# A change to a kernel

A Trainium2 kernel in raw Bass for eight cores. Each change is traced through the code before it is run; then its result is given, and at the end why.

## The inputs

From the reference program:

~~~python
D_MODEL = 1024
BATCH = 8
SEQ = 4096
DEPTH = 1
MEM_LEN = 256
HG_HEADS = 4
HG_KEY_DIM = 128
HG_VAL_DIM = 128
HG_KW = HG_HEADS * HG_KEY_DIM
HG_VW = HG_HEADS * HG_VAL_DIM
HG_CHUNK = 64
ATT_Q_HEADS = 8
ATT_KV_HEADS = 2
ATT_GROUP = ATT_Q_HEADS // ATT_KV_HEADS
ATT_HEAD_DIM = 64
ATT_QW = ATT_Q_HEADS * ATT_HEAD_DIM
ATT_KVW = ATT_KV_HEADS * ATT_HEAD_DIM
WINDOW = 128
ATT_BLOCK = 128
ROPE_THETA = 500000.0
ROT_DIM = ATT_HEAD_DIM // 4
MEM_HEADS = 4
MEM_HEAD_DIM = D_MODEL // MEM_HEADS
D_FF = 2816
CONV_WIDTH = 3
NORM_EPS = 1e-6
IN_SPLITS = (HG_KW, HG_KW, HG_KW, HG_VW, HG_VW, ATT_QW, ATT_KVW, ATT_KVW, D_MODEL, D_MODEL)
IN_COLS = sum(IN_SPLITS)
SPLIT_IDX = [int(c) for c in np.cumsum(IN_SPLITS)[:-1]]
def setup_inputs(seed: int = 0) -> dict:
    key = jax.random.key(seed)
    ks = jax.random.split(key, 24)
    def nrm(k, shape, scale):
        return jax.random.normal(k, shape, jnp.float32) * scale
    def gain(k, shape):
        return 1.0 + 0.02 * jax.random.normal(k, shape, jnp.float32)
    L, D = DEPTH, D_MODEL
    return {
        'x': nrm(ks[0], (BATCH, SEQ, D), 1.0),
        'mem': nrm(ks[1], (BATCH, MEM_LEN, D), 1.0),
        'positions': jnp.broadcast_to(jnp.arange(SEQ, dtype=jnp.int32), (BATCH, SEQ)),
        'norm_mix': gain(ks[2], (L, D)),
        'w_in': nrm(ks[3], (L, D, IN_COLS), D ** -0.5),
        'lower_bounds': nrm(ks[4], (2, L + 1, HG_KW), 0.5),
        'hg_norm': gain(ks[5], (L, HG_VW)),
        'attn_sink': nrm(ks[6], (L, ATT_Q_HEADS), 0.5),
        'w_br_rec': nrm(ks[7], (L, HG_VW, D), HG_VW ** -0.5),
        'w_br_att': nrm(ks[8], (L, ATT_QW, D), ATT_QW ** -0.5),
        'w_mix_out': nrm(ks[9], (L, D, D), D ** -0.5),
        'norm_mem': gain(ks[10], (L, D)),
        'norm_mem_kv': gain(ks[11], (L, D)),
        'w_mem_q': nrm(ks[12], (L, D, D), D ** -0.5),
        'w_mem_kv': nrm(ks[13], (L, D, 2 * D), D ** -0.5),
        'w_mem_o': nrm(ks[14], (L, D, D), D ** -0.5),
        'norm_ffn': gain(ks[15], (L, D)),
        'w_up': nrm(ks[16], (L, D, 2 * D_FF), D ** -0.5),
        'conv_w': nrm(ks[17], (L, CONV_WIDTH, D_FF), CONV_WIDTH ** -0.5),
        'conv_b': nrm(ks[18], (L, D_FF), 0.01),
        'w_down': nrm(ks[19], (L, D_FF, D), D_FF ** -0.5),
        'final_norm': gain(ks[20], (D,)),
    }
~~~

## The kernel

This version passes the check below. Parts that the changes do not touch are left out, as marked.

~~~python
import numpy as np
import concourse.bass as bass
import concourse.mybir as mybir
from concourse.bass_utils import run_bass_kernel_spmd
F32 = mybir.dt.float32
BF16 = mybir.dt.bfloat16
I32 = mybir.dt.int32
AF = mybir.ActivationFunctionType
ALU = mybir.AluOpType
D = 1024
KC = 8
T = 512
# ... lines 13 to 17 left out
DFF = 2816
JF = DFF // 128
# ... lines 20 to 28 left out
RING_A = [("fzf", 2), ("q", 4), ("gr", 2), ("mg", 12), ("wo", 4), ("mq", 4), ("mo", 4)]
RING_B = [("up", 22), ("dn", 11)]
GROUPS = [("fzf", "q", "gr"), ("mg", "wo"), ("mq", "mo"), ("up",), ("dn",)]
def wall_index():
# ... lines 33 to 40 left out
    for g, names in enumerate(GROUPS):
# ... lines 42 to 46 left out
        bounds.append(off)
# ... lines 48 to 60 left out
def build_wall(inp):
    w_in = inp["w_in"][0]
    segs = []
    def add(arr):
        segs.append(arr.reshape(128, -1))
# ... lines 66 to 81 left out
    wba = inp["w_br_att"][0].reshape(2, 4, 64, D).transpose(1, 0, 2, 3).reshape(512, D)
# ... lines 83 to 109 left out
def build_consts():
# ... lines 111 to 121 left out
        if r < 16:
            invf[pp, 0] = inv_freq[r % 8]
            phase_s[pp, 0] = np.pi if r < 8 else 0.0
    key = p[:, None]
    q = np.arange(128)[None, :]
    ones = np.ones((128, 128))
    arrs = [chunk & (s <= t), chunk & (s >= t), m01, invf, phase_c, phase_s,
            np.eye(128), ones / D, ones / 128, ones, key >= q, key <= q]
    return np.ascontiguousarray(np.concatenate([np.asarray(a, np.float32) for a in arrs], axis=1))
def offsets(table):
    index = {}
    off = 0
    for name, n in table:
        index[name] = (off, n)
        off += n
    return index, off
class Lane:
    def __init__(self, eng):
        self.e = eng
        self.passed = {}
    def wait_ge(self, sem, n):
        if n > self.passed.get(sem, 0):
            self.e.wait_ge(sem, n)
            self.passed[sem] = n
def stage_order(NT):
    order = [("n1S", 0), ("n1M", 0), ("nkS", 0), ("nkM", 0), ("an", 0)]
    for i in range(NT):
        y = [("sc", i - 1, p) for p in range(5)] if i else []
        for name in ("fz", "sc", "qr", "e1", "sc", "ir", "e2", "sc", "n1S", "kv", "an", "n1M", "e3", "sc", "kT", "sc", "mk"):
            if name == "sc":
                order += [y.pop(0)] if y else []
            elif name in ("n1S", "n1M", "an"):
# ... lines 154 to 185 stand in the diff
    nc = bass.Bass("TRN2", target_bir_lowering=False)
    NT = SEQ // T
    NBLK = SEQ // 128
    widx, wgroup, wcast0, wbounds, LTOT = wall_index()
    pidx, NPAR = offsets(PARAMS)
    cidx, NCON = offsets(CONSTS)
    bidx, NCONB = offsets(CONSTB)
    x_d = nc.dram_tensor("x", [128, KC, SEQ], F32, kind="ExternalInput").ap()
    mem_d = nc.dram_tensor("mem", [128, KC, MEM], F32, kind="ExternalInput").ap()
    pos_d = nc.dram_tensor("pos", [1, SEQ], I32, kind="ExternalInput").ap()
    wall_d = nc.dram_tensor("wall", [128, LTOT], F32, kind="ExternalInput").ap()
    par_d = nc.dram_tensor("par", [128, NPAR], F32, kind="ExternalInput").ap()
    con_d = nc.dram_tensor("con", [128, NCON + NCONB], F32, kind="ExternalInput").ap()
    out_d = nc.dram_tensor("out", [128, KC, SEQ], F32, kind="ExternalOutput").ap()
    wscr_d = nc.dram_tensor("wscr", [128, LTOT], BF16).ap()
    ob_d = nc.dram_tensor("obscr", [NBLK, 128, 512], F32).ap()
    nts_d = nc.dram_tensor("ntscr", [NT, 128, KC * T], BF16).ap()
    vs_d = nc.dram_tensor("vscr", [NT, 128, 4 * 512], BF16).ap()
    sqs_d = nc.dram_tensor("sqscr", [NT, 128, 4 * T], BF16).ap()
    rot_d = nc.dram_tensor("rotscr", [NT, 128, 2 * T], F32).ap()
    k_d = nc.dram_tensor("kscr", [128, SEQ], BF16).ap()
    VW = 66
    v_d = nc.dram_tensor("vvscr", [128, NBLK * 2 * VW], BF16).ap()
    def sb(name, shape, dt):
        return nc.alloc_sbuf_tensor("sb_" + name, shape, dt)
    con = sb("con", [128, NCON], F32)
    conb = sb("conb", [128, NCONB], BF16)
    par = sb("par", [128, NPAR], F32)
    cwh = sb("cwh", [128, 88], F32)
    sm = sb("sm", [128, 56], F32)
    hT = [sb(f"hT{i}", [128, KC, HWID], F32) for i in range(2)]
    nA = sb("nA", [128, KC, T], BF16)
    nF = sb("nF", [128, KC, T], BF16)
    XA = sb("XA", [128, 20, T], BF16)
    XF = sb("XF", [128, JF, T], BF16)
    LF = sb("LF", [128, 4, T + 4], F32)
    BQ = sb("BQ", [128, 4, T], F32)
    TH = sb("TH", [128, 4, T], F32)
# ... lines 224 to 228 left out
    Vm = sb("Vm", [128, 2, D], BF16)
# ... lines 230 to 233 left out
    U = sb("U", [128, 4, 128], F32)
    S16 = sb("S16", [128, 2, 4, 128], BF16)
    KTw = sb("KTw", [128, 6 * 128], BF16)
    Vw = sb("Vw", [128, 6, 2, VW], BF16)
    PT = sb("PT", [128, 6, 512], BF16)
    oatok = sb("oatok", [128, 2, 512], BF16)
    dsm = sb("dsm", [128, 2, 8], F32)
    la = sb("la", [128, 4, NCH], F32)
    lbt = sb("lbt", [128, 4, NCH], F32)
    lg = sb("lg", [128, 4, NCH], F32)
    gam = sb("gam", [128, 2, 4, NCH], F32)
    carry = sb("carry", [128, 2, 4], F32)
    gcar = sb("gcar", [128, JF, 2], F32)
    ucar = sb("ucar", [128, 2, JF], F32)
    bnd = sb("bnd", [128, 2, JF], F32)
    bt = sb("bt", [128, 2, JF], F32)
    actl = sb("actl", [128, JF], BF16)
    PS = [nc.alloc_psum_tensor(f"ps{i}", [128, 512], F32) for i in range(8)]
    sems = {}
    def S(name):
        if name not in sems:
            sems[name] = nc.alloc_semaphore("s_" + name)
        return sems[name]
    def cs(name):
        off, n = cidx[name]
        return con[:, off:off + n]
    def cb(name):
        off, n = bidx[name]
        return conb[:, off:off + n]
    def pr(name, a, b):
        off, _ = pidx[name]
        return par[:, off + a:off + b]
    OG, OA, QR = 8, 12, 16
    hp = lambda ti: hT[(ti + 1) % 2]
    nbuf = lambda idx: nA if idx % 2 == 0 else nF
    scan_home = lambda u: XF if u < 8 and u % 2 else XA
# ... lines 270 to 276 stand in the diff
    nM = XA[:, 12:16, :].rearrange("p a (b n) -> p (a b) n", b=2)
    MK = XA[:, 16:20, :].rearrange("p a n -> p (a n)")
    VAW = XF[:, 16:18, :].rearrange("p a n -> p (a n)")
    PTi = PT[:, :, :].bitcast(I32).rearrange("p (a b) n -> p a (b n)", b=2)
    PTf = PT[:, :, :].bitcast(F32).rearrange("p (a b) n -> p a (b n)", b=2)
    posi = oatok[:, :, :].bitcast(I32).rearrange("p a n -> p (a n)")
    order = stage_order(NT)
    where = {st: i for i, st in enumerate(order)}
    assert len(where) == len(order)
    norm_no = {}
    for st in order:
# ... lines 288 to 297 stand in the diff
        return 4 * (n - 1 if n < 64 else n - 2) + hd + 1
    def chunk_of(u, ci):
        return ci if u >= 8 else NCH - 1 - ci
    def pair_of(u, p):
        return p if u >= 8 else 3 - p
    sc_no, pt_no = {}, {}
    for a in range(NBLK):
        for kv in range(2):
            for s in range(3):
                if 0 <= a - 1 + s < NBLK:
                    sc_no[a, kv, s] = len(sc_no) + 1
                    if s != 1:
                        pt_no[a, kv, s] = len(pt_no) + 1
    blocks_of = lambda a: [s for s in range(3) if 0 <= a - 1 + s < NBLK]
    sc_end = lambda ti: sc_no[4 * ti + 3, 1, 2 if 4 * ti + 4 < NBLK else 1] if ti >= 0 else 0
    bank_of = {}
    loads = {"A": [], "B": []}
    freed = {"A": [], "B": []}
    nslots = {"A": NA, "B": NB}
    def pe_program():
        pe = Lane(nc.tensor)
        PE = nc.tensor
        at = {"pos": 0, "X": 0, "Y": 0}
        bank_free = {}
        def take(ring, key, sem, n):
            b = (4 if ring == "X" else 0) + at[ring] % 4
            at[ring] += 1
            if b in bank_free:
                pe.wait_ge(*bank_free[b])
            bank_free[b] = (sem, n)
            bank_of[key] = b
            return PS[b]
        def weights(ring, name, sem, n, pos=None):
            m = len(loads[ring])
            loads[ring].append(name)
            freed[ring].append((sem, n, at["pos"] if pos is None else pos))
# ... lines 334 to 343 left out
        def norm_M(kind, t):
            q = nq(kind, t)
            N = MEM if kind == "nk" else 1 if kind == "ep" else T
            ps = take("Y" if kind in ("fin", "ep") else "X", ("ms", q), S("rs"), 2 * q + 1)
            pe.wait_ge(S("conb"), 16)
            for k in range(KC):
                pe.wait_ge(S("sq"), 8 * q + k + 1)
                PE.matmul(ps[:, 0:N], cb("onesD"), squares_home(kind, k)[:, 0:N], start=(k == 0), stop=(k == KC - 1)).then_inc(S("msk"), 1)
        def fz(u):
# ... lines 353 to 356 left out
            for hd in range(4):
                if u < 8:
                    w, o, n, q = WR[:, 0:4096], hd * 1024, nbuf(u), nq("n1", u)
                else:
                    if hd % 2 == 0:
                        w = weights("A", f"fzf{hd // 2}", S("fz"), 4 * u + hd + 2)
                    o, n, q = hd % 2 * 1024, nA, None
                ps = take("X", ("fz", u, hd), S("th"), 4 * u + hd + 1)
                project(ps, w, o, lambda k: n[:, k, :], q=q).then_inc(S("fz"), 1)
# ... lines 366 to 393 left out
        def mk(i):
            pe.wait_ge(S("mkl"), 16 * (i + 1))
            pe.wait_ge(S("nrm"), 8 * nq("nk", 0) + 8)
# ... lines 397 to 406 left out
        def kT(u):
# ... lines 408 to 410 left out
            for half in range(2):
                ps = take("X", ("kT", u, half), S("ktok"), 2 * u + half + 1)
# ... lines 413 to 417 left out
                mm.then_inc(S("kT"), 1)
        def scan_out(u, p):
            pi, qt, v = pair_of(u, p), scan_home(u), vt_home(u)
            o_done = (S("obc"), 4 * u + p + 1) if u < 8 else (S("osum"), 4 * (u - 8) + p + 1)
            pso = take("Y" if u < 8 else "X", ("o", u, p), *o_done)
# ... lines 423 to 435 left out
        def sc(u, p):
# ... lines 437 to 440 left out
            ring = "Y" if u < 8 else "X"
# ... lines 442 to 453 left out
            for ci in (2 * p, 2 * p + 1):
                n = 8 * u + ci
                p0 = 64 * (chunk_of(u, ci) % 2)
                psU = take(ring, ("Up", n), S("U"), 4 * n + 4)
# ... lines 458 to 468 left out
        def gr(ti):
            for hd in range(4):
                if hd % 2 == 0:
                    w = weights("A", f"gr{hd // 2}", S("gr"), 4 * ti + hd + 2)
                ps = take("X", ("gr", ti, hd), S("sgr"), 4 * ti + hd + 1)
                project(ps, w, hd % 2 * 1024, lambda k: nA[:, k, :]).then_inc(S("gr"), 1)
        def att(ti, k, kvh):
# ... lines 476 to 490 left out
            if k <= 3:
# ... lines 492 to 494 left out
                for s in blocks_of(a):
                    ps = take("X", ("sc", a, kvh, s), S("pexp"), sc_no[a, kvh, s])
                    PE.matmul(ps[:, :].rearrange("p (h t) -> p h t", h=4), KTw[rows, (k + s) * 128:(k + s + 1) * 128],
                              XA[rows, QR:QR + 4, k * 128:(k + 1) * 128], start=True, stop=True).then_inc(S("sc"), 1)
# ... lines 499 to 506 left out
        def og1(ti):
# ... lines 508 to 512 left out
        def m(ti, j):
# ... lines 514 to 527 left out
            pe.wait_ge(S("og"), 4 * ti + 4)
# ... lines 529 to 532 left out
        def wo(ti, half):
            pe.wait_ge(S("mg"), 24 * ti + 24)
            for j in range(4 * half, 4 * half + 4):
                if j % 2 == 0:
                    w = weights("A", f"wo{j // 2}", S("wo"), 8 * ti + j + 2)
                ps = take("X", ("wo", 8 * ti + j), S("h1"), 8 * ti + j + 1)
                project(ps, w, j % 2 * 1024, lambda k: XA[:, k, :]).then_inc(S("wo"), 1)
        def mq(ti, half):
            for j in range(4 * half, 4 * half + 4):
                if j % 2 == 0:
                    w = weights("A", f"mq{j // 2}", S("mq"), 8 * ti + j + 2)
                ps = take("X", ("mq", 8 * ti + j), S("qm"), 8 * ti + j + 1)
                project(ps, w, j % 2 * 1024, lambda k: nA[:, k, :], q=nq("nm", ti)).then_inc(S("mq"), 1)
        def mh(ti, h):
# ... lines 547 to 568 left out
        def mo(ti, half):
            pe.wait_ge(S("om"), 8 * ti + 8)
            for j in range(4 * half, 4 * half + 4):
                if j % 2 == 0:
                    w = weights("A", f"mo{j // 2}", S("mo"), 8 * ti + j + 2)
                ps = take("X", ("mo", 8 * ti + j), S("h2"), 8 * ti + j + 1)
                project(ps, w, j % 2 * 1024, lambda k: XA[:, OG + k, :]).then_inc(S("mo"), 1)
        def up(ti, jf):
            i = JF * ti + jf
            w = weights("B", f"up{jf}", S("pg"), i + 1)
            ps = take("Y", ("pu", i), S("fx"), i + 1)
            project(ps, w, 0, lambda k: nF[:, k, :], q=nq("nf", ti)).then_inc(S("pu"), 1)
            ps = take("Y", ("pg", i), S("si"), i + 1)
            project(ps, w, 1024, lambda k: nF[:, k, :]).then_inc(S("pg"), 1)
        dnw = {}
        def down(tj, j, rhs, N, stage):
            ps = take("Y", ("dn", 8 * tj + j), S("h3"), 8 * tj + j + 1)
            for k in range(JF):
                f = j * JF + k
                if f % 16 == 0:
                    last = (f + 15) // JF
                    dnw["w"] = weights("B", f"dn{f // 16}", S("dn"), 8 * tj + last + 1, stage(last))
                mm = PE.matmul(ps[:, 0:N], dnw["w"][:, f % 16 * 128:f % 16 * 128 + 128], rhs(k), start=(k == 0), stop=(k == JF - 1))
            return mm
        def dn(ti, j):
            pe.wait_ge(S("fx"), JF * (ti + 1))
            down(ti, j, lambda k: XF[:, k, :], T, lambda jl: where["dn", ti, jl]).then_inc(S("dn"), 1)
        def ep(_):
            pe.wait_ge(S("actl"), 4)
            for j in range(8):
                down(NT, j, lambda k: actl[:, k:k + 1], 1, lambda jl: where["ep", 0]).then_inc(S("dn"), 1)
        stage = {"n1M": lambda t: norm_M("n1", t), "nkM": lambda t: norm_M("nk", t), "nmM": lambda t: norm_M("nm", t),
                 "nfM": lambda t: norm_M("nf", t), "finM": lambda t: norm_M("fin", t), "epM": lambda t: norm_M("ep", t),
                 "fz": fz, "qr": qr, "ir": ir, "kv": kv, "mk": mk, "kT": kT, "sc": sc, "q": q, "gr": gr, "at": att, "og1": og1,
                 "m": m, "wo": wo, "mq": mq, "mh": mh, "mo": mo, "up": up, "dn": dn, "ep": ep}
        for pos, st in enumerate(order):
            at["pos"] = pos
            if st[0] in stage:
                stage[st[0]](*st[1:])
    def act_program():
        ac = Lane(nc.scalar)
        act = nc.scalar.activation
        copy = nc.scalar.copy
        eps = sm[:, 48:49]
        def norm_S(kind, t):
            q = nq(kind, t)
            N = MEM if kind == "nk" else 1 if kind == "ep" else T
            ac.wait_ge(S("msk"), 8 * q)
            if kind == "n1":
                src, c0 = hT[t % 2], H0
                ac.wait_ge(S(f"xl{t % 2}"), 16 * (t // 2 + 1))
                ac.wait_ge(S("sqd"), 4 * t)
            elif kind == "nk":
                src, c0 = BQm, 0
# ... lines 623 to 634 stand in the diff
                    ac.wait_ge(ready[kind][0], ready[kind][1] + k + 1)
                act(squares_home(kind, k)[:, 0:N], src[:, k, c0:c0 + N], AF.Square).then_inc(S("sq"), 1)
        def norm_M(kind, t):
            q = nq(kind, t)
            N = MEM if kind == "nk" else 1 if kind == "ep" else T
            rs = RS[:, q % 2, 0:N]
            ac.wait_ge(S("msk"), 8 * q + 8)
            ac.wait_ge(S("nrm"), 8 * (q - 1))
            act(rs, PS[bank_of["ms", q]][:, 0:N], AF.Ln, bias=eps).then_inc(S("rs"), 1)
            ac.wait_ge(S("rs"), 2 * q + 1)
            act(rs, rs, AF.Exp, scale=-0.5).then_inc(S("rs"), 1)
        def an(idx):
            for s in range(2):
                ac.wait_ge(S("rp"), 11 * idx + 6 + 5 * s)
                act(rot[:, s, :], rot[:, s, :], AF.Sin).then_inc(S("sin"), 1)
        def fz(u):
# ... lines 651 to 657 stand in the diff
        def qr(u):
            for hd in range(4):
                ac.wait_ge(S("qr"), 4 * u + hd + 1)
                ac.wait_ge(S("sqd"), 4 * u + hd - 1)
                act(MG[:, hd % 2, :], PS[bank_of["qr", u, hd]][:, :], AF.Tanh, scale=0.5).then_inc(S("qs"), 1)
        def e1(u):
            d = 1 if u < 8 else 0
            ac.wait_ge(S("smv"), 4)
# ... lines 666 to 673 stand in the diff
                act(LF[:, hd, 1:T + 1], TH[:, hd, :], AF.Ln, scale=sm[:, 8 + c:9 + c], bias=sm[:, 16 + c:17 + c]).then_inc(S("lf"), 1)
        def e2(u):
            sign = 1.0 if u < 8 else -1.0
            ac.wait_ge(S("hv"), hv_base(u + 1))
            act(LF[:, :, 1:T + 1], BQ[:, :, :], AF.Exp, scale=sign).then_inc(S("ex"), 1)
            ac.wait_ge(S("ex"), 2 * u + 1)
            act(BQ[:, :, :], BQ[:, :, :], AF.Exp, scale=-sign).then_inc(S("ex"), 1)
            ac.wait_ge(S("lg"), 3 * u + 2)
            ac.wait_ge(S("U"), 32 * (u - 1))
            act(gam[:, u % 2], lg[:, :, :], AF.Exp).then_inc(S("gam"), 1)
        def ir(u):
            ac.wait_ge(S(f"vst{u % 2}"), 16 * (u // 2))
            ac.wait_ge(S("hgo"), 4 * (u - 1))
            v = vt_home(u)
            for blk in range(4):
                ac.wait_ge(S("ir"), 4 * u + blk + 1)
                copy(v[:, blk, :], PS[bank_of["ir", u, blk]][:, :]).then_inc(S("vt"), 1)
        def kv(u):
            ac.wait_ge(S("init"), 1)
            ac.wait_ge(S("vwst"), 16 * u)
            ac.wait_ge(S("va"), u + 1)
            copy(Vw[:, 0:4, :, 0:64], PS[bank_of["va", u]][:, :].rearrange("p (b g c) -> p b g c", b=4, g=2)).then_inc(S("vst"), 1)
        def mk(i):
            ac.wait_ge(S("mk"), i + 1)
            psr = PS[bank_of["mk", i]][:, :].rearrange("p (a b) -> p a b", a=2)
            if i < 4:
                copy(KmT[:, 2 * i:2 * i + 2, :], psr).then_inc(S("mkc"), 1)
            else:
                copy(Vm[:, :, 256 * (i - 4):256 * (i - 3)], psr).then_inc(S("mkc"), 1)
        def kT(u):
            ac.wait_ge(S("Up"), 8 * u)
            ac.wait_ge(S("ogm"), 4 * (u - 8))
            for half in range(2):
                ac.wait_ge(S("kT"), 2 * u + half + 1)
                psb = PS[bank_of["kT", u, half]][:, :].bitcast(BF16)
                copy(ktok[:, 2 * half:2 * half + 2, :], psb.rearrange("p (b n) -> p b n", b=2)).then_inc(S("ktok"), 1)
        def sc(u, p):
            if p < 4:
                for ci in (2 * p, 2 * p + 1):
# ... lines 713 to 718 left out
                    for hd in range(4):
                        ac.wait_ge(S("U"), 4 * (n - 1) + hd + 1)
                        act(S16[:, n % 2, hd, :], U[:, hd, :], AF.Copy, scale=gam[:, u % 2, hd, c:c + 1]).then_inc(S("s16"), 1)
# ... lines 722 to 726 left out
            if p > 0 and u >= 8:
# ... lines 728 to 730 left out
                act(ktok[:, p - 1, :], TH[:, p - 1, :], AF.Square).then_inc(S("ogq"), 1)
        def gr(ti):
            ac.wait_ge(S("ro"), 8 + 4 * ti + 4)
            for hd in range(4):
                ac.wait_ge(S("gr"), 4 * ti + hd + 1)
                act(MG[:, hd, :], PS[bank_of["gr", ti, hd]][:, :], AF.Tanh, scale=0.5).then_inc(S("grt"), 1)
        def att(ti, k, kvh):
            if k <= 3:
                a = 4 * ti + k
                ac.wait_ge(S("pv"), 2 * (a - 1) + kvh + 1)
                for s in blocks_of(a):
                    i = sc_no[a, kvh, s]
                    ac.wait_ge(S("sc"), i)
                    act(PT[:, kvh * 3 + s, :], PS[bank_of["sc", a, kvh, s]][:, :], AF.Exp, scale=0.125).then_inc(S("pexp"), 1)
            if kvh == 1 and k >= 2:
                a = 4 * ti + k - 2
                ac.wait_ge(S("mo"), 8 * ti)
# ... lines 748 to 750 left out
        def og1(ti):
# ... lines 752 to 761 left out
            for i, name in ((0, "mgr"), (1, "mga")):
                ac.wait_ge(S(name), e + 1)
                act(MG[:, 2 * (j % 2) + i, :], PS[bank_of[("gr_", "ga_")[i], e]][:, :], AF.Tanh, scale=0.5).then_inc(S("sgg"), 1)
        def mq(ti, half):
            ac.wait_ge(S("wo"), 8 * ti + 8)
            for j in range(4 * half, 4 * half + 4):
                ac.wait_ge(S("mq"), 8 * ti + j + 1)
                copy(XA[:, j, :], PS[bank_of["mq", 8 * ti + j]][:, :]).then_inc(S("qm"), 1)
        def mh(ti, h):
            if h == 4:
                return
            e = 4 * ti + h
            ac.wait_ge(S("og"), 4 * ti + 4)
            ac.wait_ge(S("mpv"), 2 * (e - 1))
            for mc in range(2):
                ac.wait_ge(S("mss"), 2 * e + mc + 1)
                act(XA[:, QR + 2 * (e % 2) + mc, :], PS[bank_of["mss", e, mc]][:, :], AF.Exp, scale=1.0 / 16).then_inc(S("mp"), 1)
        def gate(ti, jf):
            i = JF * ti + jf
            ac.wait_ge(S("cv"), 3 * i + 3)
            act(PS[bank_of["pg", i]][:, :], cF[:, i % 3, :], AF.Tanh).then_inc(S("gt"), 1)
        def up(ti, jf):
            i = JF * ti + jf
            if jf > 0:
                gate(ti, jf - 1)
            pu, pg = PS[bank_of["pu", i]], PS[bank_of["pg", i]]
            for b in range(3):
                ac.wait_ge(S(f"obst{b}"), 16 * len(range(b, 4 * NT, 3)))
            ac.wait_ge(S("init"), 1)
            ac.wait_ge(S("cwh"), 1)
            ac.wait_ge(S("bnd"), 4 * ti + 4)
            ac.wait_ge(S("fx"), i - 2)
            ac.wait_ge(S("pg"), i + 1)
# ... lines 795 to 803 stand in the diff
        ac.wait_ge(S("smv"), 1)
        act(sm[:, 0:8], sm[:, 32:40], AF.Tanh, scale=0.5).then_inc(S("lb"), 1)
        ac.wait_ge(S("par"), 16)
        act(sm[:, 24:32], pr("sink", 0, 8), AF.Exp).then_inc(S("lb"), 1)
        ac.wait_ge(S("init"), 1)
        stage = {"n1M": lambda t: norm_M("n1", t), "nkM": lambda t: norm_M("nk", t), "nmM": lambda t: norm_M("nm", t),
                 "nfM": lambda t: norm_M("nf", t), "finM": lambda t: norm_M("fin", t), "epM": lambda t: norm_M("ep", t),
# ... lines 811 to 817 stand in the diff
    def dve_program():
        ve = Lane(nc.vector)
        V = nc.vector
        tt, ts, stt = V.tensor_tensor, V.tensor_scalar, V.scalar_tensor_tensor
        tcopy = V.tensor_copy
        def norm_M(kind, t):
            q = nq(kind, t)
            N = MEM if kind == "nk" else 1 if kind == "ep" else T
            rs = RS[:, q % 2, 0:N]
            if kind == "n1":
                src, c0, g, dst = hT[t % 2], H0, "g_mix", nbuf(t)
                ve.wait_ge(S(f"nst{t % 2}"), 16 * (t // 2))
                ve.wait_ge(S("va"), t - 1)
            elif kind == "nk":
                src, c0, g, dst = BQm, 0, "g_memkv", nM
            elif kind == "nm":
                src, c0, g, dst = hp(t), H0, "g_mem", nA
                ve.wait_ge(S("mga"), 8 * t + 8)
            elif kind == "nf":
                src, c0, g, dst = hp(t), H0, "g_ffn", nF
                ve.wait_ge(S("va"), 8)
                ve.wait_ge(S("nst1"), 64)
                ve.wait_ge(S("pg"), JF * t)
            elif kind == "fin":
                src, c0, g = hp(t), H0 - 1, "g_fin"
                dst = src[:, :, c0:c0 + T]
                ve.wait_ge(S("h3"), 8 * t + 8)
            else:
                src, c0, g = hp(NT - 1), H0 + T - 1, "g_fin"
                dst = src[:, :, c0:c0 + 1]
                ve.wait_ge(S("h3"), 8 * NT + 8)
            ve.wait_ge(S("rs"), 2 * q + 2)
            for k in range(KC):
                stt(dst[:, k, 0:N], src[:, k, c0:c0 + N], pr(g, k, k + 1), rs, ALU.mult, ALU.mult).then_inc(S("nrm"), 1)
        def an(idx):
            pf, nint, nf = PTf[:, 0, :], PTi[:, 1, :], PTf[:, 2, :]
# ... lines 854 to 858 left out
            for s, ph in ((0, "phase_c"), (1, "phase_s")):
# ... lines 860 to 865 left out
                tcopy(nf, nint).then_inc(S("rp"), 1)
                ve.wait_ge(S("rp"), b + 3)
                stt(tb, nf, float(-2 * np.pi), tb, ALU.mult, ALU.add).then_inc(S("rp"), 1)
# ... lines 869 to 889 left out
        def e1(u):
            ve.wait_ge(S("qt"), 4 * u)
            ve.wait_ge(S("osum"), 4 * (u - 8))
            ve.wait_ge(S("nrm"), 8 * nq("nk", 0) + 8)
# ... lines 894 to 927 left out
        def e3(u):
# ... lines 929 to 933 left out
            for hd in range(4):
                stt(home[:, 4 + hd, :], TH[:, hd, :], -1.0, LF[:, hd, 1:T + 1], ALU.add, ALU.mult).then_inc(S("kt"), 1)
# ... lines 936 to 943 left out
        def sc(u, p):
            if p > 0 and u >= 8:
# ... lines 946 to 949 left out
                tt(TH[:, p - 1, :], PS[bank_of["o", u, p - 1]][:, :], BQ[:, p - 1, :], ALU.add).then_inc(S("osum"), 1)
# ... lines 951 to 959 left out
            for ci in (2 * p, 2 * p + 1):
# ... lines 961 to 964 left out
                for hd in range(4):
                    if n in (0, 64):
                        ve.wait_ge(S("s16"), s16_count(n - 1, 3) if n else 0)
                        ve.wait_ge(S("U"), 4 * (n - 1) + hd + 1)
                        tcopy(U[:, hd, :], psU[:, hd * 128:(hd + 1) * 128]).then_inc(S("U"), 1)
                    else:
                        ve.wait_ge(S("s16"), s16_count(n, hd))
                        ve.wait_ge(S("U"), 4 * (n - 1) + hd + 1)
                        stt(U[:, hd, :], U[:, hd, :], gam[:, u % 2, hd, c:c + 1], psU[:, hd * 128:(hd + 1) * 128], ALU.mult, ALU.add).then_inc(S("U"), 1)
        def q(ti, half):
            if ti:
                ve.wait_ge(S("rold"), 16 * ti)
            else:
                ve.wait_ge(S("sqd"), 32)
                ve.wait_ge(S("msk"), 8 * nq("n1", NT - 1) + 8)
# ... lines 980 to 985 left out
        def gr(ti):
            ve.wait_ge(S("sc"), sc_end(ti))
            for hd in range(4):
                ve.wait_ge(S("grt"), 4 * ti + hd + 1)
                stt(XA[:, QR + hd, :], MG[:, hd, :], 1.0, PS[bank_of["gr", ti, hd]][:, :], ALU.add, ALU.mult).then_inc(S("sgr"), 1)
        def att(ti, k, kvh):
# ... lines 992 to 1014 left out
        def og1(ti):
            ve.wait_ge(S("ogs"), 5 * ti + 5)
            ve.wait_ge(S("osum"), 4 * ti + 4)
            tt(TH[:, :, :], TH[:, :, :], LF[:, :, 0:T], ALU.mult).then_inc(S("zz"), 1)
        def og2(ti):
            ve.wait_ge(S("zz"), ti + 1)
            ve.wait_ge(S("sgr"), 4 * ti + 4)
            ve.wait_ge(S("mo"), 8 * ti)
            for hd in range(4):
                stt(XA[:, OG + hd, :].rearrange("p (b n) -> p b n", b=4), TH[:, :, hd * 128:(hd + 1) * 128], sm[:, 49 + hd:50 + hd],
                    XA[:, QR + hd, :].rearrange("p (b n) -> p b n", b=4), ALU.mult, ALU.mult).then_inc(S("og"), 1)
        def m(ti, j):
            e = 8 * ti + j
            ve.wait_ge(S("hgo"), 4 * (8 + ti) + 4)
            for i, (n, y) in enumerate((("yr", "yr"), ("ya", "ya"))):
# ... lines 1030 to 1035 left out
        def wo(ti, half):
# ... lines 1037 to 1041 left out
            for j in range(4 * half, 4 * half + 4):
                ve.wait_ge(S("wo"), 8 * ti + j + 1)
                stt(h[:, j, H0:H0 + T], PS[bank_of["wo", 8 * ti + j]][:, :], 0.5, h[:, j, H0:H0 + T], ALU.mult, ALU.add).then_inc(S("h1"), 1)
        def mh(ti, h):
# ... lines 1046 to 1058 left out
        def mo(ti, half):
            h = hp(ti)
            ve.wait_ge(S("h1"), 8 * ti + 8)
            for j in range(4 * half, 4 * half + 4):
                ve.wait_ge(S("mo"), 8 * ti + j + 1)
                tt(h[:, j, H0:H0 + T], h[:, j, H0:H0 + T], PS[bank_of["mo", 8 * ti + j]][:, :], ALU.add).then_inc(S("h2"), 1)
        def edges(ti):
            w0, w1 = cwh[:, 0:22], cwh[:, 22:44]
            ve.wait_ge(S("cwh"), 1)
            ve.wait_ge(S("init"), 1)
            ve.wait_ge(S("c0"), JF * ti)
            ve.wait_ge(S("cv"), 3 * JF * ti)
            ve.wait_ge(S("bnd"), 4 * ti)
            tt(bnd[:, 1, :], gcar[:, :, 1], w0, ALU.mult).then_inc(S("bnd"), 1)
            tt(bt[:, 0, :], gcar[:, :, 0], w0, ALU.mult).then_inc(S("bnd"), 1)
            tt(bt[:, 1, :], gcar[:, :, 1], w1, ALU.mult).then_inc(S("bnd"), 1)
            ve.wait_ge(S("bnd"), 4 * ti + 3)
            tt(bnd[:, 0, :], bt[:, 0, :], bt[:, 1, :], ALU.add).then_inc(S("bnd"), 1)
        def product(ti, jf):
            i = JF * ti + jf
            cc = cF[:, i % 3, :]
            ve.wait_ge(S("dn"), 8 * ti)
            ve.wait_ge(S("gt"), i + 1)
            stt(cc, PS[bank_of["pg", i]][:, :], 1.0, cc, ALU.add, ALU.mult).then_inc(S("si"), 1)
            ve.wait_ge(S("si"), i + 1)
            tt(XF[:, jf, 0:1], cc[:, 0:1], ucar[:, (ti + 1) % 2, jf:jf + 1], ALU.mult)
            tt(XF[:, jf, 1:T], cc[:, 1:T], PS[bank_of["pu", i]][:, 0:T - 1], ALU.mult).then_inc(S("fx"), 1)
        def up(ti, jf):
            i = JF * ti + jf
            if jf == 0:
                edges(ti)
            else:
                product(ti, jf - 1)
            cc, pg = cF[:, i % 3, :], PS[bank_of["pg", i]]
            ve.wait_ge(S("bnd"), 4 * ti + 4)
            ve.wait_ge(S("c0"), i + 1)
            tt(cc[:, 0:2], cc[:, 0:2], bnd[:, :, jf], ALU.add).then_inc(S("cv"), 1)
            ve.wait_ge(S("cv"), 3 * i + 1)
# ... lines 1097 to 1106 stand in the diff
            w = h[:, j, H0 - 1:H0 + T - 1]
            tt(w, w, PS[bank_of["dn", 8 * ti + j]][:, :], ALU.add).then_inc(S("h3"), 1)
        def ep(_):
            edges(NT)
            ve.wait_ge(S("bnd"), 4 * NT + 4)
            tt(bt[:, 0, :], bnd[:, 0, :], cwh[:, 66:88], ALU.add).then_inc(S("actl"), 1)
            tcopy(bnd[:, 1, :], ucar[:, (NT - 1) % 2, :]).then_inc(S("actl"), 1)
            ve.wait_ge(S("actt"), 1)
            ve.wait_ge(S("actl"), 2)
            stt(bnd[:, 0, :], bt[:, 1, :], 1.0, bt[:, 0, :], ALU.add, ALU.mult).then_inc(S("actl"), 1)
            ve.wait_ge(S("actl"), 3)
            tt(actl[:], bnd[:, 0, :], bnd[:, 1, :], ALU.mult).then_inc(S("actl"), 1)
            h = hp(NT - 1)
            for j in range(8):
                ve.wait_ge(S("dn"), 8 * NT + j + 1)
                w = h[:, j, H0 + T - 1:H0 + T]
                tt(w, w, PS[bank_of["dn", 8 * NT + j]][:, 0:1], ALU.add).then_inc(S("h3"), 1)
        ve.wait_ge(S("par"), 16)
        lbr = pr("lb_raw", 0, 16).rearrange("p (d s h) -> p d s h", d=2, s=2)
        tt(sm[:, 32:40].rearrange("p (d h) -> p d h", d=2), lbr[:, :, 0, :], lbr[:, :, 1, :], ALU.subtract).then_inc(S("smv"), 1)
        ve.wait_ge(S("lb"), 1)
        ts(sm[:, 8:16], sm[:, 0:8], -0.25, 0.25, ALU.mult, ALU.add).then_inc(S("smv"), 1)
        ts(sm[:, 16:24], sm[:, 0:8], 0.25, 0.75, ALU.mult, ALU.add).then_inc(S("smv"), 1)
        ve.wait_ge(S("smv"), 3)
        ts(sm[:, 40:48], sm[:, 8:16], float(-0.5 * 128 ** -0.5), None, ALU.mult).then_inc(S("smv"), 1)
        ts(sm[:, 49:53], pr("hgn", 0, 4), 0.5, None, ALU.mult)
        ts(cwh[:], pr("conv", 0, 88), 0.5, None, ALU.mult).then_inc(S("cwh"), 1)
        ve.wait_ge(S("smv"), 4)
        ve.wait_ge(S("cwh"), 1)
        ve.wait_ge(S("con"), 16)
        ve.wait_ge(S("init"), 1)
# ... lines 1138 to 1144 stand in the diff
    def pool_program():
        po = Lane(nc.gpsimd)
        G = nc.gpsimd
        dma = G.dma_start
        casts = [[(a, min(a + CAST, g1)) for a in range(g0, g1, CAST)] for g0, g1 in zip([wcast0] + wbounds, wbounds)]
        todo = [(g, a, b) for g, part in enumerate(casts) for a, b in part]
        def direct(name, n, dst):
            dma(out=dst, in_=wall_d[:, widx[name]:widx[name] + n]).then_inc(S(f"w_{name}"), 16)
        def some_casts(n):
            for _ in range(min(n, len(todo))):
                g, a, b = todo.pop(0)
                dma(out=wscr_d[:, a:b], in_=wall_d[:, a:b]).then_inc(S(f"wall{g}"), 16)
        def mk_load(i):
            po.wait_ge(S("mk"), i)
            dma(out=MK, in_=wall_d[:, widx[f"mk{i}"]:widx[f"mk{i}"] + PIECE]).then_inc(S("mkl"), 16)
        def mk(i):
            if i + 1 < NT:
                mk_load(i + 1)
                some_casts(5)
            else:
                some_casts(len(todo))
                n_load(0)
                po.wait_ge(S("hgo"), 28)
                v_load(0)
                sq_load(0)
                kv_load(0)
                x_load(1)
        def n_load(ti):
            po.wait_ge(S("nst0"), 64)
            po.wait_ge(S("nst1"), 64)
            po.wait_ge(S("va"), 8)
            po.wait_ge(S("mq"), 8 * ti)
# ... lines 1177 to 1187 left out
        def kv_load(ti):
            po.wait_ge(S("kwst"), 16 * NT)
            po.wait_ge(S("vwst"), 16 * NT)
            po.wait_ge(S("sc"), sc_end(ti - 1))
# ... lines 1192 to 1196 left out
        def x_load(ti):
            if ti == 1:
                po.wait_ge(S("nrm"), 8 * nq("n1", NT - 2) + 8)
            else:
                po.wait_ge(S(f"st{(ti + 1) % 2}"), 16 * (ti // 2))
                po.wait_ge(S("hcar"), ti - 1)
            dma(out=hp(ti)[:, :, H0:H0 + T], in_=x_d[:, :, ti * T:(ti + 1) * T]).then_inc(S(f"xp{(ti + 1) % 2}"), 16)
        def halo(ti):
            if ti + 1 < NT:
                po.wait_ge(S("h2"), 8 * ti + 8)
                if ti > 0:
                    po.wait_ge(S(f"st{ti % 2}"), 16 * ((ti - 1) // 2 + 1))
                G.tensor_copy(hp(ti + 1)[:, :, H0 - 1:H0], hp(ti)[:, :, H0 + T - 1:H0 + T]).then_inc(S("hcar"), 1)
        def finM(t):
            po.wait_ge(S("nrm"), 8 * nq("fin", t) + 8)
            s = 1 if t == 0 else 0
            e = 31 if t == NT - 1 else 0
            dma(out=out_d[:, :, t * T - 1 + s:(t + 1) * T - 1 - e], in_=hp(t)[:, :, H0 - 1 + s:H0 + T - 1 - e]).then_inc(S(f"st{(t + 1) % 2}"), 16)
# ... lines 1215 to 1217 left out
        def epM(_):
            po.wait_ge(S("nrm"), 8 * nq("ep", 0) + 8)
# ... lines 1220 to 1223 left out
        def kT(u):
# ... lines 1225 to 1235 left out
        def att(ti, k, kvh):
            if k == 5 and ti + 1 < NT:
                kv_load(ti + 1)
        def sc(u, p):
            if u >= 8 and p == 4 and u + 1 < 2 * NT:
                v_load(u - 7)
        def mq(ti, half):
            if half == 1 and ti + 1 < NT:
                n_load(ti + 1)
        def mh(ti, h):
            if h == 4 and ti + 1 < NT:
                sq_load(ti + 1)
        def nfM(ti):
# ... lines 1249 to 1264 left out
        stage = {"mk": mk, "finM": finM, "epM": epM, "kT": kT, "q": q, "at": att, "sc": sc, "mq": mq, "mh": mh, "nfM": nfM}
        for st in order:
            if st[0] in stage:
                stage[st[0]](*st[1:])
    def sp_program():
# ... lines 1270 to 1272 left out
        first = {"A": [("fz", 32, ("fz", 7)), ("fz", 32, ("fz", 7)), ("qr", 32, ("qr", 7)), ("qr", 32, ("qr", 7))],
                 "B": [("ir", 32, ("ir", 7)), ("ir", 32, ("ir", 7)), ("qa", 16, ("kv", 7))]}
        for ring in ("A", "B"):
            for m, name in enumerate(loads[ring]):
                if m < nslots[ring]:
                    s, n, st = first[ring][m]
                    free = (S(s), n, where[st])
                else:
                    free = freed[ring][m - nslots[ring]]
                at_stage.setdefault(free[2], []).append((ring, m, name, free))
# ... lines 1283 to 1297 left out
        def n1M(idx):
            sp.wait_ge(S("nrm"), 8 * nq("n1", idx) + 8)
# ... lines 1300 to 1321 left out
        def sc(u, p):
# ... lines 1323 to 1332 left out
        stage = {"n1M": n1M, "an": an, "qr": qr, "ir": ir, "kv": kv, "sc": sc}
        for pos, st in enumerate(order):
            if st[0] in stage:
                stage[st[0]](*st[1:])
# ... lines 1337 to 1348 left out
def finish_host(out):
    return np.ascontiguousarray(out.transpose(2, 1, 0)).reshape(out.shape[2], D)
def kernel(**inputs):
    inp = {k: np.asarray(v) for k, v in inputs.items()}
    x = inp["x"].astype(np.float32, copy=False)
    B, SEQ, _ = x.shape
# ... lines 1355 to 1360 left out
    for b in range(B):
        in_maps.append({
# ... lines 1363 to 1369 left out
~~~

## The check

Each version is built for the chip and then run in the instruction-level simulator with its race detector on. The run must end, and the outputs must be finite and agree with the reference within bounds. A version can fail by a data race, a semaphore race, a deadlock, NaN or inf, wrong values, a read of memory that it has not written, or a refusal by the build. The simulator fills memory that was never written with NaN and refuses most reads of bytes that still belong to an earlier tile.

## Change 1, to the kernel above

~~~diff
--- before.py
+++ after.py
@@ -154,32 +154,29 @@
                 order += [(name, i + 1)] if i + 1 < NT else []
             else:
                 order.append((name, i))
-    for ti in range(NT + 1):
+    down = lambda ti: [("dn", ti, j) for j in range(8)] if ti >= 0 else []
+    ups = lambda ti: [("up", ti, j) for j in range(JF)] if ti >= 0 else []
+    for ti in range(NT):
         u = NT + ti
-        if ti == 0:
-            y = [("sc", NT - 1, p) for p in range(5)]
-        else:
-            y = [("up", ti - 1, j) for j in range(JF)] + [("dn", ti - 1, j) for j in range(8)]
-        if ti >= 2:
-            order.append(("finS", ti - 2))
-        if ti == NT:
-            order += [y.pop(0), ("finM", ti - 2)] + y
-            break
+        tokens = {"D": down(ti - 2) if ti else [("sc", NT - 1, p) for p in range(5)], "U": ups(ti - 1)}
         at = lambda k, kv: ("at", ti, k, kv)
-        stages = [("fz", u), ("finM", ti - 2), "Y", ("q", ti, 0), "Y", ("e1", u), ("q", ti, 1), "Y", ("e2", u), at(0, 0), "Y",
-                  at(0, 1), ("e3", u), "Y", at(1, 0), at(1, 1), "Y", ("kT", u), at(2, 0), "Y", ("sc", u, 0), at(2, 1), "Y",
-                  at(3, 0), ("sc", u, 1), "Y", at(3, 1), "Y", ("sc", u, 2), at(4, 0), at(4, 1), "Y", ("gr", ti), at(5, 1),
-                  "Y", ("sc", u, 3), "Y", ("sc", u, 4), "Y", ("og1", ti), "Y", ("og2", ti), "Y", ("m", ti, 0), ("m", ti, 1),
-                  "Y", ("m", ti, 2), ("m", ti, 3), "Y", ("m", ti, 4), ("m", ti, 5), "Y", ("m", ti, 6), ("m", ti, 7), "Y",
-                  ("wo", ti, 0), ("wo", ti, 1), ("nmS", ti), "Y", ("nmM", ti), "Y", "Y", ("mq", ti, 0), ("mq", ti, 1), "Y",
-                  ("mh", ti, 0), ("mh", ti, 1), "Y", ("mh", ti, 2), "Y", ("mh", ti, 3), ("mh", ti, 4), "Y",
-                  ("mo", ti, 0), ("mo", ti, 1), ("nfS", ti), "Y", ("nfM", ti)]
+        stages = [("fz", u), ("nfM", ti - 1), ("uf", ti - 2), "D", ("q", ti, 0), "D", ("q", ti, 1), ("e1", u), "D", at(0, 0), ("e2", u),
+                  "D", at(0, 1), ("e3", u), "D", at(1, 0), "D", at(1, 1), ("kT", u), "D", at(2, 0), ("sc", u, 0), "D", at(2, 1),
+                  ("sc", u, 1), "U", at(3, 0), ("sc", u, 2), "U", at(3, 1), ("sc", u, 3), ("gr", ti), at(4, 0), ("sc", u, 4), "U",
+                  at(4, 1), at(5, 1), ("og1", ti), "U", ("og2", ti), ("finS", ti - 2), "U", ("m", ti, 0), ("finM", ti - 2), "U",
+                  ("m", ti, 1), "U", ("m", ti, 2), ("m", ti, 3), "U", ("m", ti, 4), ("m", ti, 5), "U", ("m", ti, 6), ("m", ti, 7), "U",
+                  ("wo", ti, 0), "U", ("wo", ti, 1), ("nmS", ti), "U", "U", ("nmM", ti), "U", "U", ("mq", ti, 0), "U", ("mq", ti, 1),
+                  "U", ("mh", ti, 0), ("mh", ti, 1), "U", ("mh", ti, 2), "U", ("mh", ti, 3), "U", ("mh", ti, 4), "U", ("mo", ti, 0),
+                  "U", "U", ("mo", ti, 1), ("nfS", ti)]
         for st in stages:
-            if st == "Y":
-                order += [y.pop(0)] if y else []
-            elif st[0] != "finM" or ti >= 2:
+            if isinstance(st, str):
+                order += [tokens[st].pop(0)] if tokens[st] else []
+            elif st[1] >= 0:
                 order.append(st)
-        order += y
+        assert not tokens["D"] and not tokens["U"]
+    y = ups(NT - 1)
+    order += [("nfM", NT - 1), ("uf", NT - 2)] + down(NT - 2) + y[:1] + [("finS", NT - 2)] + y[1:3] + [("finM", NT - 2)] + y[3:]
+    order += [("uf", NT - 1)] + down(NT - 1)
     order += [("finS", NT - 1), ("ep", 0), ("finM", NT - 1), ("epS", 0), ("epM", 0)]
     return order
 def build_program(SEQ):
@@ -270,7 +267,6 @@
     vt_home = lambda u: XF[:, 12:16, :] if u < 8 and u % 2 else vtok[:, :, :]
     sq_row = lambda u: 8 if u < 8 else 0
     chunks = lambda ap: ap.rearrange("p h (c s) -> p h c s", s=C)
-    THb = TH[:, :, :].bitcast(BF16).rearrange("p a (b n) -> p (a b) n", b=2)
     LFb = LF[:, :, :].bitcast(BF16).rearrange("p a (b n) -> p (a b) n", b=2)
     MGb = MG[:, :, :].bitcast(BF16).rearrange("p a (b n) -> p (a b) n", b=2)
     BQm = BQ[:, :, :].rearrange("p a (b n) -> p (a b) n", b=2)
@@ -288,10 +284,11 @@
         if st[0][-1] == "M":
             norm_no[st[0][:-1], st[1]] = len(norm_no)
     nq = lambda kind, t: norm_no[kind, t]
+    norms_before = {st: sum(s[0][-1] == "M" for s in order[:i]) for i, st in enumerate(order) if st[0] == "e1"}
     def squares_home(kind, k):
         if kind in ("n1", "nk"):
             return MGb[:, 4 + k, :] if k < 4 else XF[:, 14 + k, :]
-        return (LFb if kind in ("fin", "ep") else THb)[:, k, 0:T]
+        return LFb[:, k, 0:T]
     def hv_base(u):
         return 4 * u if u < 8 else 32 + 3 * (u - 8)
     def s16_count(n, hd):
@@ -623,12 +620,12 @@
                 ac.wait_ge(S("memld"), 16)
             elif kind == "fin":
                 src, c0 = hp(t), H0 - 1
-                ac.wait_ge(S("zz"), min(t + 2, NT))
+                ac.wait_ge(S("zz"), min(t + 3, NT))
             elif kind == "ep":
                 src, c0 = hp(NT - 1), H0 + T - 1
             else:
                 src, c0 = hp(t), H0
-                ac.wait_ge(S("og"), 4 * t + 4)
+                ac.wait_ge(S("zz"), t + 1)
             ready = {"nm": (S("h1"), 8 * t), "nf": (S("h2"), 8 * t), "fin": (S("h3"), 8 * t), "ep": (S("h3"), 8 * NT)}
             for k in range(KC):
                 if kind in ready:
@@ -651,7 +648,6 @@
             ac.wait_ge(S("kt"), 4 * u)
             if u > 8:
                 ac.wait_ge(S("og"), 4 * (u - 8))
-                ac.wait_ge(S("msk"), 8 * nq("nf", u - 9) + 8)
             for hd in range(4):
                 ac.wait_ge(S("fz"), 4 * u + hd + 1)
                 act(TH[:, hd, :], PS[bank_of["fz", u, hd]][:, :], AF.Tanh, scale=0.5).then_inc(S("th"), 1)
@@ -666,8 +662,8 @@
             ac.wait_ge(S("init"), 1)
             ac.wait_ge(S("kt"), 4 * u)
             ac.wait_ge(S("zz"), u - 8)
-            if u >= 10:
-                ac.wait_ge(S("msk"), 8 * nq("fin", u - 10) + 8)
+            if u >= 8:
+                ac.wait_ge(S("msk"), 8 * norms_before["e1", u])
             for hd in range(4):
                 c = d * 4 + hd
                 ac.wait_ge(S("th"), 4 * u + hd + 1)
@@ -795,9 +791,8 @@
             copy(ucar[:, ti % 2, jf:jf + 1], pu[:, T - 1:T])
             copy(gcar[:, jf, :], pg[:, T - 2:T])
             act(cF[:, i % 3, :], pg[:, :], AF.Identity, scale=cwh[:, 44 + jf:45 + jf], bias=cwh[:, 66 + jf:67 + jf]).then_inc(S("c0"), 1)
-        def dn(ti, j):
-            if j == 0:
-                gate(ti, JF - 1)
+        def uf(ti):
+            gate(ti, JF - 1)
         def ep(_):
             ac.wait_ge(S("actl"), 2)
             act(bt[:, 1, :], bt[:, 0, :], AF.Tanh).then_inc(S("actt"), 1)
@@ -811,7 +806,7 @@
                  "n1S": lambda t: norm_S("n1", t), "nkS": lambda t: norm_S("nk", t), "nmS": lambda t: norm_S("nm", t),
                  "nfS": lambda t: norm_S("nf", t), "finS": lambda t: norm_S("fin", t), "epS": lambda t: norm_S("ep", t),
                  "an": an, "fz": fz, "qr": qr, "e1": e1, "e2": e2, "ir": ir, "kv": kv, "mk": mk, "kT": kT, "sc": sc, "gr": gr,
-                 "at": att, "og1": og1, "m": m, "mq": mq, "mh": mh, "up": up, "dn": dn, "ep": ep}
+                 "at": att, "og1": og1, "m": m, "mq": mq, "mh": mh, "up": up, "uf": uf, "ep": ep}
         for st in order:
             if st[0] in stage:
                 stage[st[0]](*st[1:])
@@ -1097,10 +1092,11 @@
             stt(cc[:, 1:T], pg[:, 0:T - 1], cwh[:, 22 + jf:23 + jf], cc[:, 1:T], ALU.mult, ALU.add).then_inc(S("cv"), 1)
             ve.wait_ge(S("cv"), 3 * i + 2)
             stt(cc[:, 2:T], pg[:, 0:T - 2], cwh[:, jf:jf + 1], cc[:, 2:T], ALU.mult, ALU.add).then_inc(S("cv"), 1)
+        def uf(ti):
+            product(ti, JF - 1)
         def dn(ti, j):
             h = hp(ti)
             if j == 0:
-                product(ti, JF - 1)
                 ve.wait_ge(S("h2"), 8 * ti + 8)
                 ve.wait_ge(S("hcar"), ti)
             ve.wait_ge(S("dn"), 8 * ti + j + 1)
@@ -1138,7 +1134,7 @@
         stage = {"n1M": lambda t: norm_M("n1", t), "nkM": lambda t: norm_M("nk", t), "nmM": lambda t: norm_M("nm", t),
                  "nfM": lambda t: norm_M("nf", t), "finM": lambda t: norm_M("fin", t), "epM": lambda t: norm_M("ep", t),
                  "an": an, "qr": qr, "e1": e1, "e3": e3, "kv": kv, "sc": sc, "q": q, "gr": gr, "at": att, "og1": og1, "og2": og2,
-                 "m": m, "wo": wo, "mh": mh, "mo": mo, "up": up, "dn": dn, "ep": ep}
+                 "m": m, "wo": wo, "mh": mh, "mo": mo, "up": up, "uf": uf, "dn": dn, "ep": ep}
         for st in order:
             if st[0] in stage:
                 stage[st[0]](*st[1:])
~~~

### Trace

1. Hunks in order.
- `stage_order`: `dn` of tile ti-2 and `up` of tile ti-1 now run inside iteration ti ("D" and "U" tokens). `nfM` moves past the next `fz`, `finS`/`finM` move to mid-iteration, a stage `uf` is new, and `gr`, `sc`, `at`, `q`, `e1` are reshuffled.
- `THb` is removed, and `squares_home` sends nm/nf squares to `LFb`.
- `norms_before` is added.
- ACT `norm_S`: fin waits `zz` t+3; nm/nf wait `zz` t+1 instead of `og`.
- ACT `fz` loses the nf `msk` wait; `e1` waits `msk` for all earlier norms.
- The gate and product of jf 21 move from `dn` j=0 to `uf` on ACT and DVE.

2. Token counts. "D" appears after `uf`, `q0`, `e1`, `e2`, `e3`, `at(1,0)`, `kT`, `sc 0`, which is 8 for eight downs; ti=0 pops five scan stages. "U" appears 23 times: up to `og1` 4, the next 2 around `m 0`, one each after `m` 1, 3, 5, 7 (10), `wo 0` 11, then 13 after `nmS`, 15 after `nmM`, 17 after `mq`, 21 after `mh`, 23 after `mo 0`. JF is 2816/128 = 22, so the assert holds. Names with a negative tile fall to `st[1] >= 0`, and `down(-1)`, `ups(-1)` are empty. The tail adds `nfM`, `uf`, down of NT-2, all ups of NT-1, then `uf`, down of NT-1. Each stage occurs once, as `len(where) == len(order)` requires.

3. Norm numbering. S and M stages run finS/finM, nmS/nmM, nfS, then nfM in the next iteration before anything else named M. Only one norm is open at a time, so `ac.wait_ge(S("msk"), 8 * q)` at each S covers all earlier squares. `RS[:, q % 2]` stays protected by `nrm` 8*(q-1).

4. LF as home of nm and nf squares. In iteration ti the last printed reader of LF is `tt(TH[:, :, :], TH[:, :, :], LF[:, :, 0:T]...)`, which raises `zz` to ti+1. finS(ti-2) waits min(ti+1, NT), and nmS(ti) and nfS(ti) wait ti+1. Do nf squares survive until their matmul? After nfS(ti) come `fz(u+1)`, which writes TH, and nfM. The next printed LF writer is ACT `e1`, which waits `8 * norms_before`, including that nfM. For u=9 the count includes nf(0). DVE `e1` follows DVE nfM, which waits `rs` 2q+2 and thus the matmuls. The squares also cover column 0 of each LF row; the fin squares did so already for u >= 10, so the edge columns were already dirtied before e1. The DVE `e1` lines (894-927) are left out.

5. TH without the nf wait. `fz(u)` overwrites TH after `og` 4*(u-8), the count of the previous tile's `og2` reads. ACT has also passed nfS of the previous tile, whose k=7 wait needs `h2` from DVE `mo`, so any earlier DVE use of TH is behind it. Nothing else printed holds squares in TH.

6. The residual buffers. hp(ti) and hp(ti-2) are one buffer. dn(ti-2) adds into it early in iteration ti, fin(ti-2) normalises it after `m(ti,0)`, Pool stores it, and `x_load(ti)` waits `st` 16*(ti//2). For ti=2: hp(0)=hT[1], store on `st1`, wait 16 on `st1`; this matches. `wo(ti)` comes after `m(ti,7)`, hence after finM in every queue. Its own waits are among omitted lines 1037-1041.

7. Could Pool block itself? `halo(ti)` waits the store of tile ti-1 for ti > 0, which Pool issues in finM(ti-1). Previously nfM(ti) also preceded finM(ti-1), so a halo with that wait cannot have been called from nfM for ti > 0. A call in finM (1215-1217) would stay consistent: halo(ti-1) needs `h2` 8*ti, given in iteration ti-1. A call from Pool's `q`, however, would now precede finM. Those calls are left out, so this remains an unseen risk. DVE dn(ti) waits `hcar` ti, which halo(ti-1) supplies in iteration ti+1 at the latest; dn(ti) runs in iteration ti+2.

8. XF and nF. up(ti-1) products wait `dn` 8*(ti-1), so the downs of tiles 0..ti-2 have read XF. All eight downs precede the first up of the iteration. PE dn(ti-2) waits `fx` 22*(ti-1), whose last increment is in `uf(ti-2)`, earlier in the order. nfM(ti-1) overwrites nF after `pg` 22*(ti-1), all reads by up(ti-2).

9. Y ring with fin in the middle. Let up 4 use banks a, a+1. The fin ms takes a+2, pu3's bank, freed by `fx` in DVE up 4. up 5: pu5 takes a+3 (pg3), and pg5 takes a, pu4's bank, needing product(4). Does that close a cycle? DVE up 5 runs product(4) before it waits `c0`, and ACT up 5 runs gate(4) before it waits `pg`; neither needs pg5. up 6: pg6 takes a+2 on `rs` 2q+1, from ACT finM, already ordered. No cycle. At the next iteration dn 2 needs `fx` of jf 21, from `uf`. The tail's split y[:1], y[1:3] gives the same pattern.

10. X ring with `gr` between scan 3 and scan 4. The earlier order had `gr` between scan 2 and scan 3, with o-bank release in the next DVE scan stage, so the take pattern is alike apart from the at stages. nfM takes an X bank after four fz takes; the possible wait is `th`, from ACT fz, earlier in order. `gr` writes `XA[:, QR + hd]` only after `sc_end(ti)`, and the last scores come from at(3,1), which precedes `gr`.

11. cF, gcar, ucar. ACT up waits `fx` i-2 before reusing cF[i%3]. At the next tile's first up, fx is already 22*ti through `uf`. `edges(ti)` waits `c0` 22*ti and ACT waits `bnd` 4*ti+4 before overwriting gcar. ucar alternates by tile parity and product(ti-1, 21) runs two stages before any write by a later tile.

12. Weight ring B. `freed` positions come from `at["pos"]` and `where["dn", ti, jl]`; the largest `last` is 175//22 = 7, so every key exists. Loads follow PE order, and frees are earlier stages. The SP queue therefore does not wait on later work in the printed lines.

13. Weighing. No printed line yields a fault. The riskiest new access is the nf squares kept in LF across the iteration boundary, closed by `ac.wait_ge(S("msk"), 8 * norms_before["e1", u])`. The residue is a Pool halo call, a temporary in LF among the omitted `m` lines, or a wait hidden elsewhere; a deadlock would be the likeliest failure. The forecast is a pass.

Verdict before the run: it passes the check (chance of passing: 74 in 100).

### Result

The version passed the check. It also gave the right result on a Trainium2 chip.

## Why change 1 passed

A near version deadlocked:

~~~text
DeadlockException: Deadlock detected!
simulate(): machine quiescent with 5 timeline(s) still parked — deadlock:
  Core 0: DVE waits for PE, PE waits for DVE.
  Core 0: DVE is stuck at I-23636 (EventSemaphore, just before kernel.py:985): s_sc (Sem142) is 16 and must be >= 22. PE I-3210 (Matmult, kernel.py:494) would add 1, but comes 16 instructions after I-3194, where PE is stuck; 171 more instructions would add to it.
  Core 0: PE is stuck at I-3194 (EventSemaphore, just before kernel.py:485): s_sgr (Sem152) is 0 and must be >= 1. DVE I-23638 (TensorScalarPtr, kernel.py:985) would add 1, but comes 2 instructions after I-23636, where DVE is stuck; 31 more instructions would add to it.
[cut]
~~~

From that version to this one:

~~~diff
--- before.py
+++ after.py
@@ -163,5 +163,5 @@
         stages = [("fz", u), ("nfM", ti - 1), ("uf", ti - 2), "D", ("q", ti, 0), "D", ("q", ti, 1), ("e1", u), "D", at(0, 0), ("e2", u),
                   "D", at(0, 1), ("e3", u), "D", at(1, 0), "D", at(1, 1), ("kT", u), "D", at(2, 0), ("sc", u, 0), "D", at(2, 1),
-                  ("sc", u, 1), ("gr", ti), at(3, 0), ("sc", u, 2), "U", at(3, 1), ("sc", u, 3), "U", at(4, 0), ("sc", u, 4), "U",
+                  ("sc", u, 1), "U", at(3, 0), ("sc", u, 2), "U", at(3, 1), ("sc", u, 3), ("gr", ti), at(4, 0), ("sc", u, 4), "U",
                   at(4, 1), at(5, 1), ("og1", ti), "U", ("og2", ti), ("finS", ti - 2), "U", ("m", ti, 0), ("finM", ti - 2), "U",
                   ("m", ti, 1), "U", ("m", ti, 2), ("m", ti, 3), "U", ("m", ti, 4), ("m", ti, 5), "U", ("m", ti, 6), ("m", ti, 7), "U",
~~~

One place that could break was where `gr` stands in the new stage list. DVE `gr` opens with `ve.wait_ge(S("sc"), sc_end(ti))`, since it overwrites `XA[:, QR + hd, :]`, which the score matmuls read. For ti = 0 the counts per block are 4, 6, 6, 6, so `sc_end` is 22. The last six scores come from `at(3, 0)` and `at(3, 1)`.

The passing list reads `at(3, 1), ("sc", u, 3), ("gr", ti), at(4, 0)`, so PE has issued all 22 before its four `gr` takes fill the X ring.

The near version puts `("gr", ti)` before `at(3, 0)`. Its message shows s_sc at 16, which is blocks 0 to 2. DVE needs 22, while PE waits for s_sgr >= 1. Ring X has four banks (`at[ring] % 4`), all taken by `gr`, so the next X take waits for the first `gr` bank, which `take` recorded as s_sgr at 1 for ti = 0, the count in the message; the PE line named lies in a left-out part of `att`. DVE adds to s_sgr only after its s_sc wait, and PE adds the 17th score 16 instructions after the point where it is stuck.

The rule comes from the code and the message: both queues run in program order, so an increment behind a blocked wait never comes.

The trace in hindsight. The forecast was right. Step 10 decided it: "the last scores come from at(3,1), which precedes `gr`" is the fact that the near version lacks. Step 13 ranked the LF squares as riskiest; that closure also holds in the printed lines.

False: step 11, "runs two stages before any write by a later tile". `uf` and the next tile's first `up` have 22 stages between them in a middle iteration (8 downs and 14 others) and 8 in the tail; the order itself holds. Step 7, "dn(ti) runs in iteration ti+2", holds up to NT-3; the last two tiles' downs run in the tail.

Steps 6, 7 and 13 left Pool's halo calls, `wo`'s waits and LF use in `m` to left-out lines. The pass settles those doubts for this check.

To carry over. When a stage list for in-order queues is reshuffled, take each stage that fills a whole PSUM ring and list the waits of the engine that frees those banks. Every increment that the waits ahead of a bank's release need from the filling engine must be issued before that engine next takes that bank.
